# A change to a kernel

A Trainium2 kernel in raw Bass. Each change is traced through the code before it is run; then its result is given, and at the end why.

## The inputs

From the reference program:

~~~python
D_MODEL = 1024
BATCH = 1
SEQ = 512
DEPTH = 1
HEAD_DIM = 64
N_MIX_HEADS = D_MODEL // HEAD_DIM
HEADS_PER_MIXER = N_MIX_HEADS // 4
GROUP_WIDTH = HEADS_PER_MIXER * HEAD_DIM
Q_BLOCK = 128
MOBA_BLOCK = 256
MOBA_TOPK = 3
MLA_Q_RANK = D_MODEL // 4
MLA_KV_RANK = D_MODEL // 8
MLA_NOPE = HEAD_DIM
MLA_ROPE = HEAD_DIM // 2
MLA_V = HEAD_DIM
ROPE_THETA = 10000.0
DILATED_BRANCHES = ((128, 1), (512, 4), (2048, 16))
SWA_WINDOW = 128
SWA_KV_HEADS = 2
SWA_KV_WIDTH = SWA_KV_HEADS * HEAD_DIM
D_FF = 4 * D_MODEL
EPS = 1e-6
NEG = -1e30
COL_WIDTHS = (GROUP_WIDTH, GROUP_WIDTH, GROUP_WIDTH,
              MLA_Q_RANK, MLA_KV_RANK, MLA_ROPE,
              GROUP_WIDTH, GROUP_WIDTH, GROUP_WIDTH,
              GROUP_WIDTH, SWA_KV_WIDTH, SWA_KV_WIDTH)
IN_COLS = sum(COL_WIDTHS)
DEPTH_2 = 2
GRID_W = 64
CTX_LEN = 256
N_MIXERS = 4
NEG_INF = -1e30
F32 = jnp.float32
HY_ORDER = 2
HY_SHORT = 3
HY_EMB = 33
HY_FFN = 64
HY_FAST_DECAY = 0.3
HY_SLOW_DECAY = 1.5
SW_HQ = 16
def setup_inputs(seed=0):
    out = dict(first_inputs(seed))
    for name, value in second_inputs(seed + 1).items():
        if name != "x":
            out[name + "_2"] = value
    return out
def setup_inputs(seed=0):
    import zlib
    import numpy as np
    out = dict(_drawn_inputs(seed))
    spreads = {}
    factors = {'moba_q_g': 8.0,
     'moba_k_g': 8.0,
     'mla_qlat_g': 6.769,
     'mla_kvlat_g': 4.285,
     'mla_q_g': 6.448,
     'mla_k_g': 6.579,
     'dil_q_g': 8.0,
     'dil_k_g': 8.0,
     'swa_q_g': 8.0,
     'swa_k_g': 8.0,
     'swa_sinks': 200.0,
     'group_out_g': 3.55,
     'mlp_norm_g': 3.678,
     'ctx_2': 4.925,
     'ada_b_2': 3.053,
     'norm1_w_2': 8.0,
     'norm2_w_2': 40.684,
     'final_norm_w_2': 24.833,
     'hy_b_in_2': 7.391,
     'hy_short_b_2': 6.934,
     'hy_ffn_b1_2': 3.607,
     'hy_sin_freq_2': 8.0,
     'hy_b_out_2': 64.0,
     'sw_sink_2': 8.0,
     'c_ctx_2': 2.953}
    for name, (base, spread) in spreads.items():
        noise = np.random.default_rng([zlib.crc32(name.encode()), seed]).standard_normal(out[name].shape)
        drawn = base * np.exp(spread * noise) if base else spread * noise
        out[name] = jnp.asarray(drawn.astype(out[name].dtype))
    for name, factor in factors.items():
        out[name] = (out[name] * factor).astype(out[name].dtype)
    return out
~~~

## The kernel

This version passes the check below. Parts that the changes do not touch are left out, as marked.

~~~python
from contextlib import ExitStack
import numpy as np
import concourse.bass as bass
from concourse import mybir
ALU = mybir.AluOpType
ACT = mybir.ActivationFunctionType
F32 = mybir.dt.float32
F32R = mybir.dt.float32r
AX_X = mybir.AxisListType.X
P = 128
D = 1024
KD = D // P
SEQ = 512
CTX = 256
TOK = SEQ + CTX
LT, CT = SEQ // P, CTX // P
# ... lines 17 to 23 left out
N_EXP = 16
CAP_L, CAP_C = 2 * SEQ // N_EXP, 2 * CTX // N_EXP
NS = 3
CW = 512
# ... lines 28 to 54 left out
        self.handle = handle
        self.base = 0
    def at(self, n):
        return n + self.base
class Link:
    def __init__(self, eng, signal, start=0):
        self.eng, self.counter, self.start, self.n = eng, signal, start, 0
# ... lines 62 to 68 left out
        self.core, self.name = core, f"{name}{core.stages}"
        self.mem = ExitStack()
        self.used = []
    def sb(self, name, shape, dt=F32):
        return self.mem.enter_context(self.core.nc.sbuf_tensor(f"{self.name}_{name}", shape, dt))
    def ps(self, name, banks=1):
        return self.mem.enter_context(self.core.nc.psum_tensor(f"{self.name}_{name}", [P, banks * 512], F32))
    def counter(self, name, total):
        s = self.core.counter(name)
        self.used.append((s, total))
        return s
# ... lines 80 to 89 left out
        self.nc, self.ins, self.consts, self.ctx = nc, ins, consts, ctx
        self.counters = {}
        self.stages = 0
        sb = lambda n, s: ctx.enter_context(nc.sbuf_tensor(n, s, F32))
# ... lines 94 to 112 left out
    def counter(self, name):
        if name not in self.counters:
            self.counters[name] = Counter(self.ctx.enter_context(self.nc.semaphore(name)))
        return self.counters[name]
    def col(self, name, i=0, n=None):
        at, size = VEC_AT[name]
# ... lines 119 to 130 left out
        for dst, src in place(self.slot(n)):
# ... lines 132 to 154 left out
def setup_stage(core, mod):
    nc = core.nc
    with Stage(core, "setup") as st:
# ... lines 158 to 160 left out
        with st.run() as block:
            @block.sync
            def _(sp):
# ... lines 164 to 167 left out
                for i, loaded in enumerate(core.first_loaded):
                    part = slice(n * CW * i, n * CW * (i + 1))
# ... lines 170 to 188 left out
class Modulation:
    CHUNKS = 24
    def __init__(self, core, st):
        self.core = core
# ... lines 193 to 198 left out
    def part(self, st, n):
# ... lines 200 to 202 left out
        self.mod, self.core, self.n = mod, mod.core, n
# ... lines 204 to 210 left out
        core, r = self.core, self.first + i
# ... lines 212 to 239 left out
        core, end = self.core, self.first + self.n
# ... lines 241 to 244 left out
MOD_MLA, MOD_NORM_M, MOD_NORM_H, MOD_NORM_E, MOD_NORM_S, MOD_AXIAL, MOD_NORM_F = 5, 3, 4, 4, 2, 4, 2
class NormPart:
    def __init__(self, core, st, streams, fresh=False):
        self.core, self.streams, self.fresh = core, streams, fresh
# ... lines 249 to 265 left out
        core = self.core
# ... lines 267 to 291 left out
        nc, core = self.core.nc, self.core
# ... lines 293 to 312 left out
    def scale(self, dve, i, k):
# ... lines 314 to 316 left out
        return self.core.nc.vector.scalar_tensor_tensor(out=self.core.h[:, k, c0:c0 + n], in0=self.core.x[:, k, c0:c0 + n], scalar=self.gain[:, i, k:k + 1],
                                                        in1=self.spread_to[i][:, 0:n], op0=ALU.mult, op1=ALU.mult)
def norm_stage(core, name, streams, mod=None, mod_chunks=0, fresh=False, out=None):
    nc = core.nc
    h = core.h
    with Stage(core, name) as st:
        norm = NormPart(core, st, streams, fresh)
        scaled = st.counter("norm_scaled", KD * len(streams))
        part = mod.part(st, mod_chunks) if mod else None
# ... lines 326 to 366 left out
def product_stage(core, name, widths, tokens, tiles, move, by, take, then=None):
# ... lines 368 to 475 left out
def residual_stage(core, name, gate=None):
# ... lines 477 to 565 left out
def w_in_stage(core, cols, pairs):
# ... lines 567 to 573 left out
    with Stage(core, "w_in") as st:
# ... lines 575 to 625 left out
        with st.run() as block:
# ... lines 627 to 672 left out
            def _(act):
                def take(c, t):
                    act.wait_ge(w_used.handle, w_used.at(KD * (c + 1)))
                    act.wait_ge(rooted.handle, rooted.at(1))
                    nc.scalar.activation(cols[:, t, c * CW:c * CW + widths[c]], acc[(LT * c + t) % NB][:, 0:widths[c]], ACT.Copy,
                                         scale=col[:, 2, t:t + 1]).then_inc(kept["act"].handle, 1)
# ... lines 679 to 684 left out
                for c, width in enumerate(widths):
                    for k in range(KD):
# ... lines 687 to 712 left out
                        if f is not None and f % 2 == 0:
                            act.wait_ge(turned.handle, turned.at(f + 1))
                            act.wait_ge(gained.handle, gained.at(2))
                            nc.scalar.activation(pairs[:, f, :], small[:], ACT.Copy, scale=gain[:, PAIR_GAIN[f]:PAIR_GAIN[f] + 1]).then_inc(pair_kept["act"].handle, 1)
# ... lines 717 to 719 left out
            def _(dve):
# ... lines 721 to 727 left out
                for c, width in enumerate(widths):
                    for k in range(KD):
                        n = KD * c + k
                        if c == 0:
                            dve.wait_ge(h_high.handle, h_high.at(k + 1))
                            nc.vector.scalar_tensor_tensor(out=h_lo[:, k, :], in0=x[:, k, 0:SEQ], scalar=core.col("attn_norm_g", k, 1), in1=h_hi[:, k, :],
                                                           op0=ALU.mult, op1=ALU.subtract).then_inc(h_low.handle, 1)
                        dve.wait_ge(w_high.handle, w_high.at(n + 1))
                        nc.vector.tensor_tensor(w_lo[:, n % BUFS, 0:width], by_k(core.slot(n0 + c), width)[:, k, :], w_hi[:, n % BUFS, 0:width],
                                                ALU.subtract).then_inc(w_low.handle, 1)
# ... lines 738 to 776 left out
def mla_stage(core, cols, q, kf, v, turned_qk, mod, tables):
    nc, ins = core.nc, core.ins
    with Stage(core, "mla") as st:
# ... lines 780 to 788 left out
        pl = st.ps("pl")
        pq = [st.ps(f"pq{i}") for i in range(2)]
        pk = [st.ps(f"pk{i}") for i in range(2)]
        part = mod.part(st, MOD_MLA)
# ... lines 793 to 813 left out
        with st.run() as block:
            @block.sync
            def _(sp):
# ... lines 817 to 822 left out
                for dst, src in tables.loads:
                    sp.dma_start(dst, src).then_inc(tables.loaded.handle, 16)
# ... lines 825 to 856 left out
            def _(act):
# ... lines 858 to 866 left out
                for t in range(LT):
# ... lines 868 to 871 left out
                    nc.scalar.activation(v[:, t], up[:, :, HD:2 * HD], ACT.Copy, scale=root).then_inc(k_kept.handle, 1)
                act.wait_ge(q_kept.handle, q_kept.at(LT))
                nc.scalar.activation(square[:], q[:].rearrange("p t h w -> p (t h w)"), ACT.Square, scale=float(MLA_DIM) ** -0.5).then_inc(squared.handle, 1)
# ... lines 875 to 879 left out
                nc.scalar.activation(square[:], kf[:].rearrange("p t h w -> p (t h w)"), ACT.Square, scale=float(MLA_DIM) ** -0.5).then_inc(squared.handle, 1)
# ... lines 881 to 885 left out
                for n in range(0, 2 * HEADS, 2):
                    act.wait_ge(qk_turned.handle, qk_turned.at(n + 1))
                    nc.scalar.activation(turned_qk(n), pq[0][0:MLA_DIM, :], ACT.Copy, scale=MLA_DIM ** -0.5 if n < HEADS else 1.0).then_inc(qk_kept[0].handle, 1)
# ... lines 889 to 893 left out
            def _(dve):
                link = Link(dve, chain)
                for j, g in enumerate((core.col("mla_qlat_g", 0, 1), core.col("mla_qlat_g", 1, 1), core.col("mla_kvlat_g"))):
                    dve.wait_ge(turned.handle, turned.at(j + 1))
                    nc.vector.tensor_scalar(lat[:, j, :], pl[:], g, None, ALU.mult).then_inc(lat_kept.handle, 1)
# ... lines 899 to 935 left out
def pairs_stage(core, pairs, tables, out):
# ... lines 937 to 940 left out
    with Stage(core, "pairs") as st:
# ... lines 942 to 969 left out
        with st.run() as block:
# ... lines 971 to 1024 left out
            def _(dve):
# ... lines 1026 to 1039 left out
                def copy(d):
                    dve.wait_ge(turned[1].handle, turned[1].at(d + 1))
                    if d >= 2:
                        dve.wait_ge(weighed.handle, weighed.at(d - 1))
                    nc.vector.tensor_copy(pt[:, d % 2, 1, 0:width(d)], ps_t[1][:, 0:width(d)]).then_inc(copied[1].handle, 1)
# ... lines 1045 to 1065 left out
            def _(act):
# ... lines 1067 to 1073 left out
                def copy(d):
                    act.wait_ge(turned[0].handle, turned[0].at(d + 1))
                    if d >= 2:
                        act.wait_ge(weighed.handle, weighed.at(d - 1))
                    nc.scalar.copy(pt[:, d % 2, 0, 0:width(d)], ps_t[0][:, 0:width(d)]).then_inc(copied[0].handle, 1)
                def keep_spread(n):
                    act.wait_ge(spread.handle, spread.at(n + 1))
                    nc.scalar.copy(out[:, pairs[n].tile, :], ps_b[:]).then_inc(spread_kept.handle, 1)
# ... lines 1082 to 1089 left out
def turn_heads_stage(core, name, jobs):
    nc = core.nc
    with Stage(core, name) as st:
        bank = [st.ps(f"bank{i}", 2) for i in range(4)]
# ... lines 1094 to 1096 left out
        with st.run() as block:
# ... lines 1098 to 1107 left out
            def _(act):
                for i, (src, tiles, w, dst, scale) in enumerate(jobs):
                    if by[i] == "act":
                        act.wait_ge(turned.handle, turned.at(i + 1))
                        nc.scalar.activation(dst, bank[i % 4][0:w, 0:tiles * P], ACT.Copy, scale=scale).then_inc(kept["act"].handle, 1)
            @block.vector
            def _(dve):
                for i, (src, tiles, w, dst, scale) in enumerate(jobs):
                    if by[i] == "dve":
                        dve.wait_ge(turned.handle, turned.at(i + 1))
                        nc.vector.tensor_scalar(dst, bank[i % 4][0:w, 0:tiles * P], scale, None, ALU.mult).then_inc(kept["dve"].handle, 1)
def window_stage(core, q, k, v_of, band, sink, out):
# ... lines 1120 to 1126 left out
    with Stage(core, "window") as st:
# ... lines 1128 to 1131 left out
        part = st.sb("part", [P, 2, 2])
# ... lines 1133 to 1166 left out
        with st.run() as block:
# ... lines 1168 to 1238 left out
            def _(dve):
                def bias_far(d):
# ... lines 1241 to 1246 left out
                    for h in range(2):
                        nc.vector.tensor_tensor_reduce(s[:, d % 3, h, 0:CTX], ps_far[h][:, 0:CTX], none[:].to_broadcast([P, CTX]), -1.0,
                                                       low[:, 2 * n + h:2 * n + h + 1], ALU.add, ALU.min, part[:, d % 2, h:h + 1]).then_inc(far_topped.handle, 1)
                def bias_near(d):
# ... lines 1251 to 1254 left out
                    for h in range(2):
                        dve.wait_ge(far_topped.handle, far_topped.at(2 * d + h + 1))
                        nc.vector.tensor_tensor_reduce(s[:, d % 3, h, CTX:CTX + w], ps_near[h][:, 0:w], band[:, (lo - i + 1) * P:(hi - i + 1) * P], -1.0,
                                                       part[:, d % 2, h:h + 1], ALU.add, ALU.min, top[:, n, i, h:h + 1]).then_inc(topped.handle, 1)
# ... lines 1259 to 1291 left out
            def _(act):
                def exp(d):
                    n, i = step[d]
                    for h in range(2):
                        act.wait_ge(topped.handle, topped.at(2 * d + h + 1))
                        row = s[:, d % 3, h, 0:width(d)]
                        nc.scalar.activation(row, row, ACT.Exp, bias=top[:, n, i, h:h + 1], scale=-1.0, accum_out=total[:, n, i, h:h + 1]).then_inc(raised.handle, 1)
# ... lines 1299 to 1302 left out
                def copy(d):
                    if d >= 2:
                        act.wait_ge(weighed.handle, weighed.at(d - 1))
                    for h in range(2):
                        act.wait_ge(turned[h].handle, turned[h].at(d + 1))
                        nc.scalar.copy(pt[:, d % 2, h, 0:4 * P], ps_t[h][:]).then_inc(copied[h].handle, 1)
                def keep_spread(n):
                    act.wait_ge(spread.handle, spread.at(n + 1))
                    nc.scalar.copy(out[:, n, 0:SEQ], ps_b[:]).then_inc(spread_kept.handle, 1)
# ... lines 1312 to 1319 left out
def group_norm_stage(core, o):
    nc = core.nc
    G = 4
    with Stage(core, "groups") as st:
# ... lines 1324 to 1334 left out
        with st.run() as block:
# ... lines 1336 to 1339 left out
            def _(act):
                for g in range(G):
                    nc.scalar.activation(square[:, 2 * g, :], o[:, 2 * g, :], ACT.Square, scale=2.0).then_inc(squared[0].handle, 1)
# ... lines 1343 to 1411 left out
        for at, v_at, table, tile in ((A_Q, A_V, tables.moba, 0), (C_Q, C_V, tables.dil, 4)):
# ... lines 1413 to 1428 left out
TURNS = D // QC
# ... lines 1430 to 1439 left out
def hyena_stage(core, gate):
# ... lines 1441 to 1451 left out
    with Stage(core, "hyena") as st:
# ... lines 1453 to 1474 left out
        ctx = [st.ps(f"ctx{i}") for i in range(2)]
# ... lines 1476 to 1501 left out
        gated = st.counter("hy_gated", 2 * TURNS)
# ... lines 1503 to 1517 left out
        def await_item(eng, it, what, n):
            eng.wait_ge(ip_done.handle, ip_done.at(items.index((it, what, n)) + 1))
# ... lines 1520 to 1531 left out
        with st.run() as block:
            @block.sync
            def _(sp):
                core.used = n0 + 3 * TURNS
                for dst, src in ((net_z, core.consts["filter_z"]), (net_w1[:], ins["hy_ffn_w1_2"]), (net_w2[:], ins["hy_ffn_w2_2"]),
                                 (net_col[:, 0:1], ins["hy_ffn_b1_2"].unsqueeze(1)), (net_col[:, 1:2], ins["hy_ffn_b2_2"].unsqueeze(1)),
                                 (net_col[:, 2:3], ins["hy_sin_freq_2"][0].unsqueeze(1)), (net_col[:, 3:4], ins["hy_sin_freq_2"][1].unsqueeze(1))):
                    sp.dma_start(dst, src).then_inc(net_loaded.handle, 16)
# ... lines 1540 to 1554 left out
            def _(pe):
# ... lines 1556 to 1622 left out
                def outwards(it):
                    n = n0 + 4 + 3 * it if it < TURNS - 1 else n0 + 3 * TURNS - 1
                    core.await_chunk(pe, n)
                    pe.wait_ge(gated.handle, gated.at(it * 2 + 2))
# ... lines 1627 to 1649 left out
                for it in range(TURNS):
# ... lines 1651 to 1671 left out
                    pe.wait_ge(gated.handle, gated.at(it * 2 + 1))
# ... lines 1673 to 1707 left out
            def _(act):
                def keep_even(it, m0, e0):
                    for s in range(6):
                        act.wait_ge(sp_done.handle, sp_done.at(spec_at(it, m0 + s)))
                        act.wait_ge(sp_free.handle, sp_free.at(4 + spec_at(it, m0 + s - 2)))
                        nc.scalar.copy(even[:, s % 2, :], spec[(m0 + s) % 4][:, 0:QC]).then_inc(even_kept.handle, 1)
# ... lines 1714 to 1720 left out
                def weights_high(it, i):
                    if i in (0, 4):
                        core.await_chunk(act, chunk(it, i))
                    for half in range(2):
# ... lines 1725 to 1730 left out
                        nc.scalar.copy(w_hi[:, (2 * i + half) % W_BUFS], piece(core.slot(chunk(it, i)), i, 4 * half, 4)).then_inc(w_high.handle, 1)
                def keep_projection(it, i):
# ... lines 1733 to 1738 left out
                    nc.scalar.activation(raw(i)[:, SEQ + 3:UP - 1], bc[:, 0:CTX], ACT.Identity, bias=b).then_inc(raw_kept.handle, 1)
                    if i + 2 < NP:
                        weights_high(it, i + 2)
                def centre(it, i):
                    at = (i // 2) * KD + 2 * it + i % 2
                    act.wait_ge(raw_kept.handle, kept_at(it - 1, i))
                    nc.scalar.activation(u[:, i, 0:UP - 2], raw(i)[:, 1:UP - 1], ACT.Identity, bias=core.col("hy_short_b_2", at, 1),
                                         scale=core.col("hy_short_w_2", 24 + at, 1)).then_inc(centred.handle, 1)
                def turn_filters_round(it):
                    act.wait_ge(win_loaded.handle, win_loaded.at(64 * (it + 1)))
                    nc.scalar.activation(w3[64:P, :, 1, :], w3[64:P, :, 0, :], ACT.Identity, scale=-1.0).then_inc(turned_round.handle, 1)
                weights_high(-1, 0)
                for k in range(KD):
                    nc.scalar.copy(h_hi[:, k, :], h[:, k, :]).then_inc(h_high.handle, 1)
                weights_high(-1, 1)
                for i in range(NP):
# ... lines 1755 to 1757 left out
                    if i in (1, 3):
                        layer = i // 2
                        act.wait_ge(net_reduced.handle, net_reduced.at(layer + 1))
                        nc.scalar.activation((net_h1, h2[0:64])[layer], net_arg, ACT.Sin).then_inc(net_bent.handle, 1)
# ... lines 1762 to 1764 left out
                nc.scalar.copy(h2[64:P, SEQ + 1:TOK], h2[0:64, SEQ + 1:TOK]).then_inc(repeated.handle, 1)
# ... lines 1766 to 1769 left out
                for it in range(TURNS):
# ... lines 1771 to 1788 left out
                    if full:
# ... lines 1790 to 1794 left out
                        act.wait_ge(gated.handle, gated.at(it * 2 + 2))
# ... lines 1796 to 1798 left out
            def _(dve):
                link = Link(dve, chain)
                def weights_low(it, i, half):
                    dve.wait_ge(w_high.handle, w_high.at((it + 1) * 2 * NP + 2 * i + half + 1))
                    n = chunk(it, i)
                    nc.vector.tensor_tensor(piece(core.slot_low(n), i, 4 * half, 4), piece(core.slot(n), i, 4 * half, 4), w_hi[:, (2 * i + half) % W_BUFS],
                                            ALU.subtract).then_inc(w_low.handle, 1)
# ... lines 1806 to 1837 left out
                def gates(it, o):
                    for j in range(2):
# ... lines 1840 to 1852 left out
                        else:
                            last.then_inc(gated.handle, 1)
                            dve.wait_ge(gated.handle, gated.at(it * 2 + o + 1))
# ... lines 1856 to 1863 left out
                def add_out(it, j):
# ... lines 1865 to 1869 left out
                    nc.vector.scalar_tensor_tensor(out=x[:, j, SEQ:TOK], in0=bc[:, 0:CTX], scalar=gate[1][:, j:j + 1], in1=x[:, j, SEQ:TOK], op0=ALU.mult, op1=ALU.add).then_inc(ip_dve.handle, 1)
                def sine_argument(layer):
                    dve.wait_ge(net_done.handle, net_done.at(layer + 1))
# ... lines 1873 to 1883 left out
                for k in range(KD):
                    dve.wait_ge(h_high.handle, h_high.at(k + 1))
                    nc.vector.tensor_tensor(h_lo[:, k, :], h[:, k, :], h_hi[:, k, :], ALU.subtract).then_inc(h_low.handle, 1)
# ... lines 1887 to 1910 left out
                for it in range(TURNS):
# ... lines 1912 to 1946 left out
                    for j in range(KD):
                        add_out(it, j)
                        if it + 1 < TURNS - 1 and j < 2:
                            weights_low(it + 1, j, 0)
                            weights_low(it + 1, j, 1)
                        if full and 2 <= j < 5:
# ... lines 1953 to 1959 stand in the diff
    E = N_EXP
    W, C0 = (3 * E, 2 * E) if ctx else (E, 0)
    with Stage(core, "route") as st:
        tok_hi = st.sb("tok_hi", [P, LT, D], F32R)
        tok_lo = st.sb("tok_lo", [P, LT, D], F32R)
# ... lines 1965 to 1967 left out
        pick_l = st.sb("pick_l", [P, LT, E, CAP_L], F32R)
        assert core.reserved == (1 if ctx else 0)
        if ctx:
            lent = core.slot(core.used + NS - 1)
            own_gates = lent[0:2 * E, 0:D]
            tok_ctx_hi, tok_ctx_lo = ([sp_l[:, 4 * i + 2 * t:4 * i + 2 * t + 2, :].rearrange("p a n -> p (a n)") for t in range(CT)] for i in range(2))
            pick_c = st.sb("pick_c", [P, CT, E, CAP_C], F32R)
            gated_c = lent[:, D:D + CT * E * CAP_C].rearrange("p (t e s) -> p t e s", t=CT, e=E)
        else:
            own_gates = st.sb("own_gates", [2 * E, D])
# ... lines 1978 to 1983 left out
        aff_parts = st.sb("aff_parts", [P, LT, 2, E], F32R)
        top = st.sb("top", [P, tiles])
        total = st.sb("total", [P, tiles])
# ... lines 1987 to 1993 stand in the diff
        bank = [st.ps(f"bank{i}") for i in range(4)]
        halves = [(t, j) for t in range(tiles) for j in range(2)]
        home = bank + bank + [pr[:, 512:1024], pr[:, 0:512], pl, pr[:, 512:1024]]
# ... lines 1997 to 2017 left out
        gathered = st.counter("route_gathered", ng)
        kept = [st.counter("route_kept_act", ng // 2), st.counter("route_kept_dve", ng // 2)]
# ... lines 2020 to 2026 stand in the diff
        spread_kept = [st.counter("route_spread_act", len(scatters) // 2), st.counter("route_spread_dve", len(scatters) // 2)]
        chain = st.counter("dve_chain", 0)
        spans = [(0, SEQ)] + ([(SEQ, CTX)] if ctx else [])
# ... lines 2030 to 2032 left out
        with st.run() as block:
            @block.sync
            def _(sp):
                sp.dma_start(router[:, :, 0:E], ins["moe_router_2"][layer].rearrange("(k p) e -> p k e", p=P)).then_inc(loaded.handle, 16)
                sp.dma_start(number[:], core.consts["slot_number"]).then_inc(loaded.handle, 16)
                if not ctx:
                    for i, (_, e, half) in enumerate(KEPT_DOWN):
                        w = ins["moe_down"][layer * N_EXP + e, half].rearrange("p (c q n) -> p c q n", c=4, n=CTX)
# ... lines 2041 to 2044 left out
                        for c in range(4):
                            sp.dma_start(kept_down(core, i, c, kept_own), w[:, c]).then_inc(kept_loaded.handle, 16)
            @block.gpsimd
            def _(pool):
                nc.gpsimd.memset(router[:, :, E:2 * E], 0.0)
                nc.gpsimd.memset(aff[:], 0.0)
                nc.gpsimd.memset(unit[:], 1.0)
                nc.gpsimd.memset(one[0:W, :], 1.0).then_inc(cleared.handle, 1)
            @block.tensor
            def _(pe):
# ... lines 2055 to 2096 left out
                for t in range(LT):
                    last = nc.tensor.transpose(pa[:, t * W:(t + 1) * W], pos[0:W, t * P:(t + 1) * P], core.ident[0:W, 0:W])
# ... lines 2099 to 2113 left out
                for c in range(2):
                    for t in range(LT):
                        last = nc.tensor.matmul(pr[0:2 * E, c * 512:(c + 1) * 512], aff_parts[:, t].rearrange("p a e -> p (a e)"),
                                                pick_l[:, t, 8 * c:8 * c + 8, :].rearrange("p e s -> p (e s)"), start=(t == 0), stop=(t == LT - 1))
# ... lines 2118 to 2120 left out
                for i in range(nl, ng):
                    pe.wait_ge(kept[i % 2].handle, kept[i % 2].at((i - 4) // 2 + 1))
                    for t in range(CT):
# ... lines 2124 to 2130 stand in the diff
                for i, (s, j) in enumerate(scatters):
                    if i >= 4:
# ... lines 2133 to 2140 stand in the diff
                d, c, s = gathers[i]
                if s == "l":
                    return xe_l[:, 8 * c:8 * c + 8, d, :], bank[i % 4][:].rearrange("p (e s) -> p e s", s=CAP_L)
                return xe_c[:, :, d, :], bank[i % 4][:].rearrange("p (e s) -> p e s", s=CAP_C)
            def place(i):
                s, j = scatters[i]
                return (sp_l[:, j, :], bank[i % 4][:]) if s == "l" else (sp_c[:, j, :], bank[i % 4][:, 0:CTX])
            @block.scalar
            def _(act):
                def high(i):
# ... lines 2151 to 2153 left out
                    nc.scalar.copy(dst[:, j * 512:(j + 1) * 512], home[i][:, 0:512]).then_inc(tok_kept.handle, 1)
# ... lines 2155 to 2162 left out
                nc.scalar.copy(aff_parts[:, :, 0, :], aff[:, :, 0:E]).then_inc(aff_high.handle, 1)
# ... lines 2164 to 2166 left out
                for i in range(0, ng, 2):
                    act.wait_ge(gathered.handle, gathered.at(i + 1))
                    dst, src = keep(i)
                    nc.scalar.copy(dst, src).then_inc(kept[0].handle, 1)
                    if ctx and i == 6:
                        high(11)
                act.wait_ge(gates_found.handle, gates_found.at(1))
                for odd in range(2):
                    for half in range(2):
                        nc.scalar.copy(gate_rows[64 * half:64 * half + 64, :].rearrange("p (j o) -> p o j", o=2)[:, odd, :],
                                       pl[64 * odd:64 * odd + 64, 0:E // 2]).then_inc(gates_kept.handle, 1)
                for i in range(0, len(scatters), 2):
# ... lines 2179 to 2184 stand in the diff
                    t, j = halves[i]
                    dve.wait_ge(tok_kept.handle, tok_kept.at(i + 1))
                    hi, lo = (tok_hi[:, t], tok_lo[:, t]) if t < LT else (tok_ctx_hi[t - LT], tok_ctx_lo[t - LT])
                    o = slice(j * 512, (j + 1) * 512)
                    nc.vector.tensor_tensor(lo[:, o], home[i][:, 0:512], hi[:, o], ALU.subtract).then_inc(tok_split.handle, 1)
# ... lines 2190 to 2200 left out
                logits = pl[:, 0:tiles * E].rearrange("p (t e) -> p t e", e=E)
                link(nc.vector.tensor_reduce(top[:], logits, AX_X, ALU.max))
                nc.vector.tensor_tensor(soft[:], logits, top[:].unsqueeze(2).to_broadcast([P, tiles, E]), ALU.subtract).then_inc(shifted.handle, 1)
# ... lines 2204 to 2207 left out
                if ctx:
                    nc.vector.tensor_tensor(aff[:, 0:CT, C0:C0 + E], soft[:, LT:tiles, :], total[:, LT:tiles].unsqueeze(2).to_broadcast([P, CT, E]), ALU.mult)
# ... lines 2210 to 2214 left out
                src = sel
                for r in range(CAP_L // 8):
# ... lines 2217 to 2219 left out
                    src = work
# ... lines 2221 to 2231 left out
                nc.vector.tensor_tensor(aff_parts[:, :, 1, :], aff[:, :, 0:E], aff_parts[:, :, 0, :], ALU.subtract).then_inc(aff_split.handle, 1)
# ... lines 2233 to 2238 left out
                for i in range(1, ng, 2):
# ... lines 2240 to 2244 left out
                    dst, src = keep(i)
                    nc.vector.tensor_copy(dst, src).then_inc(kept[1].handle, 1)
                    if ctx and i == 9:
                        low(11)
                if ctx:
                    for t in range(CT):
                        last = nc.vector.tensor_tensor(gated_c[:, t], pick_c[:, t].bitcast(F32), aff_of("c", t).unsqueeze(2).to_broadcast([P, E, CAP_C]), ALU.mult)
                    last.then_inc(gated.handle, 1)
# ... lines 2253 to 2256 left out
                for i in range(1, len(scatters), 2):
                    dve.wait_ge(spread.handle, spread.at(i + 1))
                    dst, src = place(i)
                    nc.vector.tensor_copy(dst, src).then_inc(spread_kept[1].handle, 1)
                n_links.append(link.n)
        st.used = [(s, n) if s is not chain else (chain, n_links[0]) for s, n in st.used]
# ... lines 2263 to 2274 left out
def kept_down(core, i, c, own):
# ... lines 2276 to 2278 left out
    if n < 6:
        return core.h[:].rearrange("p k n -> p (k n)")[:, D * n:D * (n + 1)].rearrange("p (q n) -> p q n", n=CTX)
    return core.x[:, 4 * (n - 6):4 * (n - 5), SEQ:TOK]
def expert_chunks(core, layer, ctx):
    def place(what, e, i):
        w = core.ins[f"moe_{what}"]
        return lambda slot: [(slot[:], w[layer * N_EXP + e, i])]
    return [place(*c) for c in ring_order(ctx)]
SCATTER_TWO = (("gu", 2), ("down", 0), ("down", 1))
def scatter_plan(ctx, spare, more):
    plan, ready = [], []
    last = len(EXPERT_ORDER) - 1
    owner = {}
    def bank(banks):
        b = min(banks, key=lambda b: owner.get(b, -1))
        owner[b] = len(plan)
        return b
    for n, (what, e, i) in enumerate(EXPERT_ORDER):
        ready = [(wait - 1, item) for wait, item in ready]
        for _ in range(2 if (what, i) in SCATTER_TWO else 0) if ctx else range(1):
            if ready and ready[0][0] <= 0 and n != last:
                plan.append((n, *ready.pop(0)[1], bank(spare)))
        if what == "down" and i == DOWN_CHUNKS - 1:
            if e % 2 == 1:
                ready += [(2, ("l", e // 2, d)) for d in range(KD)]
            if ctx and e % 4 == 3:
                ready += [(2, ("c", e // 4, d)) for d in range(KD)]
# ... lines 2306 to 2312 stand in the diff
    E = N_EXP
    at = {item: n for n, item in enumerate(ring_order(ctx))}
    streams = ("l", "c") if ctx else ("l",)
    with Stage(core, "experts") as st:
        if not ctx:
            st.sb("kept_own", [P, 4, D])
        act_l = st.sb("act_l", [P, FH])
        hid_l = st.sb("hid_l", [P, FH])
        turn_l = st.sb("turn_l", [P, 4, 2, CAP_L])
        if ctx:
            act_c = st.sb("act_c", [P, FQ])
# ... lines 2324 to 2329 stand in the diff
        pg_l, pu_l, py_l, pt = st.ps("pg_l"), st.ps("pu_l"), st.ps("py_l"), st.ps("pt")
        if ctx:
            pg_c, pu_c, py_c = st.ps("pg_c"), st.ps("pu_c"), st.ps("py_c")
            banks, spare, more = [st.ps("psc"), pt, pg_l, pu_l, pg_c, pu_c], [0, 1], [2, 3, 4, 5]
        else:
            banks, spare, more = [st.ps(f"psc{i}") for i in range(3)] + [pg_l, pu_l], [0, 1, 2], [3, 4]
# ... lines 2336 to 2341 left out
        y_kept = {s: st.counter(f"ex_y_kept_{s}", E) for s in streams}
        y_seen = st.counter("ex_y_seen", E)
        y_rested = st.counter("ex_y_rested", E)
# ... lines 2345 to 2350 stand in the diff
                return
            eng.wait_ge(core.freed.handle, n0 + at[item] + 1)
        def scattered_of(s, group):
            return scattered.at(place[s, group, KD - 1] + 1)
        with st.run() as block:
# ... lines 2356 to 2361 left out
            def _(pe):
                def gate_up(e, i):
                    w = core.slot(n0 + at["gu", e, i])[:].rearrange("p (k m n) -> p k m n", k=2, m=2)
                    some = [(kk, m) for kk in range(2) for m in range(2)]
                    def lat():
                        for kk, m in some:
                            k = 2 * i + kk
                            for half in range(2):
                                last = nc.tensor.matmul((pg_l, pu_l)[m][64 * half:64 * half + 64, :], xe_l[:, e, k, :], w[:, kk, m, FH * half:FH * (half + 1)],
# ... lines 2371 to 2408 left out
                def turn_lat(e):
                    pe.wait_ge(hid_made["l"].handle, hid_made["l"].at(e + 1))
                    if ctx:
                        here = [j for j, item in enumerate(plan) if item[4] == 1 and item[0] < at["gu", e + 1, 0] ] if e + 1 < E else [j for j, item in enumerate(plan) if item[4] == 1 and item[0] < at["down", e, 0]]
# ... lines 2413 to 2419 left out
                def turn_ctx(e):
                    pe.wait_ge(hid_made["c"].handle, hid_made["c"].at(e + 1))
                    pe.wait_ge(turn_kept["l"].handle, turn_kept["l"].at(e + 1))
                    for c in range(2):
# ... lines 2424 to 2433 stand in the diff
                    before = [j for j in range(m) if plan[j][4] == bank]
                    if before:
                        pe.wait_ge(added.handle, added.at(before[-1] + 1))
                    if s == "l":
                        for part in (y_high, y_low):
# ... lines 2439 to 2445 stand in the diff
                    if (what, e, i) in at:
                        core.await_chunk(pe, n0 + at[what, e, i])
                    else:
                        pe.wait_ge(kept_loaded.handle, kept_loaded.at(16 * 4 * len(KEPT_DOWN)))
                    if what == "gu":
# ... lines 2451 to 2458 left out
                    else:
                        if i == 0:
# ... lines 2461 to 2464 left out
                            for s in streams:
                                pe.wait_ge(turn_kept[s].handle, turn_kept[s].at(e + 1))
                                if e:
                                    pe.wait_ge(y_kept[s].handle, y_kept[s].at(e))
                            if e:
                                pe.wait_ge(y_rested.handle, y_rested.at(e))
# ... lines 2471 to 2475 left out
            def _(act):
                def silu(e):
                    await_used(act, ("gu", e, GU_CHUNKS - 1))
# ... lines 2479 to 2485 left out
                def keep_turned(e):
                    act.wait_ge(turned["l"].handle, turned["l"].at(e + 1))
                    nc.scalar.copy(turn_l[:].rearrange("p c h s -> p (c h s)"), pt[:]).then_inc(turn_kept["l"].handle, 1)
                    if ctx:
                        act.wait_ge(turned["c"].handle, turned["c"].at(e + 1))
                        nc.scalar.copy(turn_c[:].rearrange("p c q s -> p (c q s)"), pt[:, 0:FQ]).then_inc(turn_kept["c"].handle, 1)
                def keep_y(e):
                    await_used(act, ("down", e, DOWN_CHUNKS - 1))
                    if e:
                        act.wait_ge(y_rested.handle, y_rested.at(e))
                    nc.scalar.copy(y_whole[:], py_l[:]).then_inc(y_seen.handle, 1)
                    act.wait_ge(y_seen.handle, y_seen.at(e + 1))
                    if e >= 4:
                        act.wait_ge(scattered.handle, scattered_of("l", e // 2 - 2))
                    rows = slice((e % 2) * CAP_L, (e % 2 + 1) * CAP_L)
                    nc.scalar.copy(y_high[rows, e // 2 % 2, 0:FH], y_whole[0:CAP_L, :])
# ... lines 2502 to 2512 stand in the diff
                        keep_y(e - 1)
                    keep_turned(e)
                keep_y(E - 1)
            @block.vector
            def _(dve):
                def product(e):
                    for s in streams:
# ... lines 2520 to 2523 left out
                        if s == "l":
                            nc.vector.scalar_tensor_tensor(out=v, in0=a, scalar=gate_rows[:, e:e + 1], in1=u, op0=ALU.mult, op1=ALU.mult).then_inc(hid_made[s].handle, 1)
                        else:
                            nc.vector.tensor_tensor(v, a, u, ALU.mult).then_inc(hid_made[s].handle, 1)
                def rest_of_y(e):
                    dve.wait_ge(y_seen.handle, y_seen.at(e + 1))
                    if e >= 4:
                        dve.wait_ge(scattered.handle, scattered_of("l", e // 2 - 2))
                    rows = slice((e % 2) * CAP_L, (e % 2 + 1) * CAP_L)
                    for half in range(2):
# ... lines 2534 to 2539 stand in the diff
                        dve.wait_ge(added.handle, added.at(m - KD + 1))
                    c0, n, j = (0, SEQ, 0) if s == "l" else (SEQ, CTX, 1)
                    nc.vector.scalar_tensor_tensor(out=x[:, d, c0:c0 + n], in0=banks[bank][:, 0:n], scalar=gate[j][:, d:d + 1], in1=x[:, d, c0:c0 + n],
                                                   op0=ALU.mult, op1=ALU.add).then_inc(added.handle, 1)
                m = 0
                for n, (what, e, i) in enumerate(EXPERT_ORDER):
                    if what == "gu" and i == GU_CHUNKS - 1:
# ... lines 2547 to 2552 stand in the diff
def moe(core, layer, ctx, gate):
    with Stage(core, "moe") as st:
# ... lines 2555 to 2568 stand in the diff
    with Stage(core, "axial") as st:
        rope = st.sb("rope", [P, 2, LT, 32])
        tmp = [st.sb(f"tmp{i}", [P, 4, H, 32]) for i in range(2)]
# ... lines 2572 to 2574 left out
        part = ada.part(st, MOD_AXIAL)
        with st.run() as block:
# ... lines 2577 to 2583 left out
            def _(pe):
                for i in range(MOD_AXIAL):
                    part.step(pe, i)
            @block.scalar
            def _(act):
                for i in range(MOD_AXIAL):
                    part.keep_row(act, i)
# ... lines 2591 to 2617 left out
        lat, both = list(range(LT)), list(range(LT + CT))
# ... lines 2619 to 2631 left out
        at = layer * 48 + i * KD
# ... lines 2633 to 2653 left out
        core = Core(nc, ins, consts, ctx)
# ... lines 2655 to 2765 left out
    for (name, _), part in zip((row for rows in VEC_ROWS for row in rows), cols):
        at, n = VEC_AT[name]
# ... lines 2768 to 2810 left out
~~~

## The check

Each version is built for the chip and then run in the instruction-level simulator with its race detector on. The run must end, and the outputs must be finite and agree with the reference within bounds. A version can fail by a data race, a semaphore race, a deadlock, NaN or inf, wrong values, a read of memory that it has not written, or a refusal by the build. The simulator fills memory that was never written with NaN and refuses most reads of bytes that still belong to an earlier tile.

## Change 1, to the kernel above

~~~diff
--- before.py
+++ after.py
@@ -1953,7 +1953,7 @@
                             convolve(it + 1, j)
                 links.append(link.n)
         st.used = [(s, n) if s is not chain else (chain, links[0]) for s, n in st.used]
-def route_stage(core, layer, ctx, xe_l, xe_c, sp_l, sp_c, gate_rows, kept_loaded, kept_own):
+def route_stage(core, layer, ctx, xe_l, xe_c, sp_l, sp_c, gate_rows, gate_c, kept_loaded, kept_own):
     nc, ins = core.nc, core.ins
     tiles = LT + (CT if ctx else 0)
     cols = tiles * P
@@ -1987,7 +1987,7 @@
         best = st.sb("best", [W, 8])
         at = st.sb("at", [P, LT, W])
         warm = st.sb("warm", [1, 1])
-        unit = st.sb("unit", [2 * E, 1])
+        unit = st.sb("unit", [P, 1])
         pl = st.ps("logits")
         pr = st.ps("by_expert", 2)
         pa = st.ps("places")
@@ -2020,7 +2020,7 @@
         gated = st.counter("route_gated", 1) if ctx else None
         gates_met = st.counter("route_gates_met", 1)
         gates_owned = st.counter("route_gates_owned", 1)
-        gates_found = st.counter("route_gates_found", 1)
+        gates_found = st.counter("route_gates_found", 2 if ctx else 1)
         gates_kept = st.counter("route_gates_kept", 4)
         scatters = [("l", j) for j in range(E // 2)] + ([("c", j) for j in range(E // 4)] if ctx else [])
         spread = st.counter("route_spread", len(scatters))
@@ -2124,7 +2124,7 @@
                         gather(i, t)
                 pe.wait_ge(gates_owned.handle, gates_owned.at(1))
                 for j in range(E // 2):
-                    last = nc.tensor.matmul(pl[:, j:j + 1], own_gates[:, j * P:(j + 1) * P], unit[:], start=True, stop=True)
+                    last = nc.tensor.matmul(pl[:, j:j + 1], own_gates[:, j * P:(j + 1) * P], unit[0:2 * E], start=True, stop=True)
                 last.then_inc(gates_found.handle, 1)
                 for i in (0, 1):
                     pe.wait_ge(kept[i].handle, kept[i].at(ng // 2))
@@ -2133,8 +2133,13 @@
                         pe.wait_ge(spread_kept[i % 2].handle, spread_kept[i % 2].at((i - 4) // 2 + 1))
                     if s == "c" and j == 0:
                         pe.wait_ge(gated.handle, gated.at(1))
+                        for g in range(E // 4):
+                            for t in range(CT):
+                                last = nc.tensor.matmul(pa[:, g:g + 1], gated_c[:, t, 4 * g:4 * g + 4, :].rearrange("p e s -> p (e s)"), unit[:],
+                                                        start=(t == 0), stop=(t == CT - 1))
+                        last.then_inc(gates_found.handle, 1)
                     for t in range(LT if s == "l" else CT):
-                        src = pick_l[:, t, 2 * j:2 * j + 2, :].bitcast(F32) if s == "l" else gated_c[:, t, 4 * j:4 * j + 4, :]
+                        src = (pick_l[:, t, 2 * j:2 * j + 2, :] if s == "l" else pick_c[:, t, 4 * j:4 * j + 4, :]).bitcast(F32)
                         last = nc.tensor.transpose(bank[i % 4][:, t * P:(t + 1) * P], src.rearrange("p e s -> p (e s)"), core.ident[:])
                     last.then_inc(spread.handle, 1)
             def keep(i):
@@ -2179,6 +2184,9 @@
                     act.wait_ge(spread.handle, spread.at(i + 1))
                     dst, src = place(i)
                     nc.scalar.copy(dst, src).then_inc(spread_kept[0].handle, 1)
+                if ctx:
+                    act.wait_ge(gates_found.handle, gates_found.at(2))
+                    nc.scalar.copy(gate_c[:], pa[:, 0:E // 4])
             @block.vector
             def _(dve):
                 def low(i):
@@ -2306,7 +2314,7 @@
     for _, item in ready:
         plan.append((last, *item, bank(spare + more)))
     return plan
-def experts_stage(core, layer, ctx, xe_l, xe_c, sp_l, sp_c, gate_rows, gate, kept_loaded, kept_own):
+def experts_stage(core, layer, ctx, xe_l, xe_c, sp_l, sp_c, gate_rows, gate_c, gate, kept_loaded, kept_own):
     nc = core.nc
     n0 = core.used
     x = core.x
@@ -2324,6 +2332,8 @@
             hid_c = st.sb("hid_c", [P, FQ])
             turn_c = st.sb("turn_c", [P, 2, 4, CAP_C])
             y_c = st.sb("y_c", [P, 2, D])
+            y_c_high = st.sb("y_c_high", [P, D], F32R)
+            y_c_low = st.sb("y_c_low", [P, D], F32R)
         y_whole = st.sb("y_whole", [P, FH], F32R)
         y_high = st.sb("y_high", [P, 2, D], F32R)
         y_low = st.sb("y_low", [P, 2, D], F32R)
@@ -2345,6 +2355,9 @@
         scattered = st.counter("ex_scattered", len(plan))
         added = st.counter("ex_added", len(plan))
         kept_used = None if ctx else st.counter("ex_kept_used", len(KEPT_DOWN))
+        if ctx:
+            gated_high = st.counter("ex_gated_high", E // 4)
+            gated_low = st.counter("ex_gated_low", E // 4)
         def await_used(eng, item):
             if item not in at:
                 eng.wait_ge(kept_used.handle, kept_used.at(KEPT_DOWN.index(item) + 1))
@@ -2424,10 +2437,11 @@
                         last = nc.tensor.transpose(pt[:, c * P:(c + 1) * P], hid_c[:, c * P:(c + 1) * P], core.ident[:])
                     last.then_inc(turned["c"].handle, 1)
                 def scatter(m, s, group, d, bank):
-                    if d == 0:
-                        pe.wait_ge(y_kept[s].handle, y_kept[s].at((2 if s == "l" else 4) * (group + 1)))
-                        if s == "l":
-                            pe.wait_ge(y_rested.handle, y_rested.at(2 * (group + 1)))
+                    if d == 0 and s == "l":
+                        pe.wait_ge(y_kept[s].handle, y_kept[s].at(2 * (group + 1)))
+                        pe.wait_ge(y_rested.handle, y_rested.at(2 * (group + 1)))
+                    if d == 0 and s == "c":
+                        pe.wait_ge(gated_low.handle, gated_low.at(group + 1))
                     if ctx and bank == 1:
                         e_turned = max(e for e in range(E) if e + 1 == E and plan[m][0] >= at["down", e, 0] or e + 1 < E and plan[m][0] >= at["gu", e + 1, 1])
                         pe.wait_ge(turn_kept["c"].handle, turn_kept["c"].at(e_turned + 1))
@@ -2439,7 +2453,8 @@
                             last = nc.tensor.matmul(banks[bank][:], part[:, group % 2, d * P:(d + 1) * P], sp_l[:, group, :].bitcast(F32R),
                                                     start=(part is y_high), stop=(part is y_low))
                     else:
-                        last = nc.tensor.matmul(banks[bank][:, 0:CTX], y_c[:, group % 2, d * P:(d + 1) * P], sp_c[:, group, :], start=True, stop=True)
+                        for part in (y_c_high, y_c_low):
+                            last = nc.tensor.matmul(banks[bank][:, 0:CTX], part[:, d * P:(d + 1) * P], sp_c[:, group, :], start=(part is y_c_high), stop=(part is y_c_low))
                     last.then_inc(scattered.handle, 1)
                 m = 0
                 for n, (what, e, i) in enumerate(EXPERT_ORDER):
@@ -2502,11 +2517,17 @@
                     nc.scalar.copy(y_high[rows, e // 2 % 2, FH:D], y_whole[CAP_L:P, :]).then_inc(y_kept["l"].handle, 1)
                     if ctx:
                         if e >= 8:
-                            act.wait_ge(scattered.handle, scattered_of("c", e // 4 - 2))
+                            act.wait_ge(gated_low.handle, gated_low.at(e // 4 - 1))
                         rows = slice((e % 4) * CAP_C, (e % 4 + 1) * CAP_C)
                         for q in range(4):
                             last = nc.scalar.copy(y_c[rows, e // 4 % 2, FQ * q:FQ * (q + 1)], py_c[CAP_C * q:CAP_C * (q + 1), 0:FQ])
                         last.then_inc(y_kept["c"].handle, 1)
+                        if e % 4 == 3:
+                            g = e // 4
+                            act.wait_ge(y_kept["c"].handle, y_kept["c"].at(4 * (g + 1)))
+                            if g:
+                                act.wait_ge(scattered.handle, scattered_of("c", g - 1))
+                            nc.scalar.activation(y_c_high[:], y_c[:, g % 2, :], ACT.Copy, scale=gate_c[:, g:g + 1]).then_inc(gated_high.handle, 1)
                 for e in range(E):
                     silu(e)
                     if e:
@@ -2534,6 +2555,12 @@
                         part = slice(64 * half, 64 * half + 64)
                         last = nc.vector.tensor_tensor(y_low[rows, e // 2 % 2, FH * half:FH * (half + 1)], py_l[part, :], y_whole[part, :], ALU.subtract)
                     last.then_inc(y_rested.handle, 1)
+                def rest_of_ctx(g):
+                    dve.wait_ge(gated_high.handle, gated_high.at(g + 1))
+                    if g:
+                        dve.wait_ge(scattered.handle, scattered_of("c", g - 1))
+                    nc.vector.scalar_tensor_tensor(out=y_c_low[:], in0=y_c[:, g % 2, :], scalar=gate_c[:, g:g + 1], in1=y_c_high[:],
+                                                   op0=ALU.mult, op1=ALU.subtract).then_inc(gated_low.handle, 1)
                 def add(m, s, group, d, bank):
                     dve.wait_ge(scattered.handle, scattered.at(m + 1))
                     if m >= KD:
@@ -2547,6 +2574,10 @@
                         product(e)
                     if what == "down" and i == DOWN_CHUNKS - 1:
                         rest_of_y(e)
+                        if ctx and e == E - 1:
+                            rest_of_ctx(e // 4)
+                    if ctx and what == "gu" and i == 0 and e % 4 == 1 and e > 1:
+                        rest_of_ctx(e // 4 - 1)
                     while m < len(plan) and plan[m][0] == n:
                         add(m, *plan[m][1:])
                         m += 1
@@ -2555,14 +2586,15 @@
         xe_l = st.sb("xe_l", [P, N_EXP, KD, CAP_L])
         sp_l = st.sb("sp_l", [P, N_EXP // 2, SEQ], F32R)
         gate_rows = st.sb("gate_rows", [P, N_EXP])
-        sp_c = st.sb("sp_c", [P, N_EXP // 4, CTX]) if ctx else None
+        sp_c = st.sb("sp_c", [P, N_EXP // 4, CTX], F32R) if ctx else None
+        gate_c = st.sb("gate_c", [P, N_EXP // 4]) if ctx else None
         spare = core.h[:].rearrange("p k n -> p (k n)")[:, 0:N_EXP * KD * CAP_C]
         xe_c = spare.rearrange("p (e k s) -> p e k s", e=N_EXP, k=KD) if ctx else None
         kept_loaded = None if ctx else st.counter("moe_kept_loaded", 16 * 4 * len(KEPT_DOWN))
         with core.nc.sbuf_tensor(f"{st.name}_kept_own", [P, 4, D // CTX, CTX], F32) as kept_own:
             pass
-        route_stage(core, layer, ctx, xe_l, xe_c, sp_l, sp_c, gate_rows, kept_loaded, kept_own)
-        experts_stage(core, layer, ctx, xe_l, xe_c, sp_l, sp_c, gate_rows, gate, kept_loaded, kept_own)
+        route_stage(core, layer, ctx, xe_l, xe_c, sp_l, sp_c, gate_rows, gate_c, kept_loaded, kept_own)
+        experts_stage(core, layer, ctx, xe_l, xe_c, sp_l, sp_c, gate_rows, gate_c, gate, kept_loaded, kept_own)
 def axial_rope_stage(core, cols, ada, band):
     nc = core.nc
     H = 20
~~~

### Trace

1. The hunks, in order.
   - `route_stage` takes `gate_c`.
   - `unit` grows from `[2 * E, 1]` to `[P, 1]`.
   - `route_gates_found` totals 2 with ctx.
   - The `pl` matmuls read `unit[0:2 * E]`.
   - Before the first "c" scatter, PE runs 4x2 matmuls into `pa[:, 0:4]`. The "c" transposes now read `pick_c` bitcast to F32.
   - ACT copies `pa[:, 0:E // 4]` to `gate_c` after its scatter copies.
   - Experts gain `y_c_high` and `y_c_low` (F32R `[P, D]`) and the counters `gated_high` and `gated_low`, 4 each.
   - The PE "c" scatter waits on `gated_low` and runs two F32R matmuls.
   - ACT `keep_y` waits on `gated_low` for `y_c` reuse and makes `y_c_high`.
   - DVE gains `rest_of_ctx`, called at ("gu", 5/9/13, 0) and at the last down of expert 15.
   - `sp_c` becomes F32R, and `gate_c` is `[P, 4]`.

2. `unit`. The pool queue runs `memset(unit[:], 1.0)`, then `memset(one[0:W, :], 1.0).then_inc(cleared...)`. All 128 partitions are now filled. The `router` and `aff` memsets already span 128 partitions under that same final increment. The Trainium skill's GPSIMD page says each core takes its instructions in turn and completion needs all eight cores, so the increment covers `unit`. The PE wait on `cleared` is in left-out lines; PE needs it for `router` as well, long before `pa` is reused.

3. The `pa` matmuls. E=16, CAP_C = 2*256/16 = 32, CT=2. The stationary operand is `gated_c[:, t, 4g:4g+4, :]`, 128 columns by 128 token rows; the moving operand is `unit` `[128,1]`; both are fp32.
   - g=0 writes column 0 with start at t=0 and stop at t=1; g=3 ends on column 3.
   - Could the start of g=1 spoil g=0? It clears accumulate bits, not data, and g=0 is complete by then.
   - Row (e%4)*32+s receives the affinity of the one chosen token, since the other products are zero.

4. Is `pa` free? PE put the transposed places there earlier, LT*48 = 192 columns. They feed the picks, and `gated_c` is made by DVE from `pick_c`. PE waits `gated.at(1)` before the new writes. `home` lists `bank`, `pr` and `pl`, never `pa`. The exact read of `pa` is left out, but the printed dependency puts it ahead of `gated`.

5. `gates_found`. PE increments at the `pl` group and later at the `pa` group. ACT's first wait needs 1, and only the first increment can come first on PE. Its second wait needs 2 and stands after the scatter copies, which do not depend on it. PE never waits for `gate_c`, so no cycle arises.

6. The `gate_c` copy carries no increment, and DVE reads it in the next stage. Is anything between? The copy is inside route's `st.run()` block, and the readers are in the experts block. Other stages also leave final outputs without a printed in-stage wait, such as the last `kept` of `turn_heads_stage`. The body of `run` is left out. If it only waited on counters, this copy would escape, so a residual doubt stays here.

7. `sp_c`. `place` writes one-hot rows, 0 or 1, through ACT and DVE copies into an F32R tile, as for `sp_l`; these values survive rounding. The transposes read `.bitcast(F32)` against the F32 identity. The scatter then has F32R on both sides. `gated_c` in the lent slot is now last read earlier on PE than before, so its lifetime only shortens.

8. Expert values. ACT writes `y_c_high = round(y_c * gate)`, and DVE writes `y_c * gate - y_c_high`. Both use a `[P,1]` scalar. Rows of `y_c` are `(e % 4) * CAP_C`, matching `gate_c` and `sp_c`. Two matmuls with start on high and stop on low sum them in `banks[bank][:, 0:CTX]`. The arithmetic equals the old weighted scatter.

9. `y_c` reuse. At e=8 (group 2, half 0) ACT waits `gated_low` >= 8//4-1 = 1, which is `rest_of_ctx(0)` finished. At e=12 it waits for 2. ACT's own read of that half precedes `gated_high`, which DVE awaited. PE no longer reads `y_c`, so the removed scatter wait has no remaining reader to protect.

10. `y_c_high` and `y_c_low` reuse. For g=1 both ACT and DVE wait `scattered_of("c", 0)`, the d=7 matmuls. PE reached those only after `gated_low` >= 1, hence after DVE read `y_c_high`. The RAW on ACT is held by `y_kept["c"].at(4 * (g + 1))`: 4 at g=0, 16 at g=3, with four experts incrementing once each.

11. Deadlock at g=0? DVE stops at ("gu",5,0) for `gated_high` 1. ACT makes it in `keep_y(3)`, after `silu(4)`, needing down 3 and `y_rested` 3. The order list itself is left out; ACT's sequence silu(e), keep_y(e-1), keep_turned(e) places down 3 about gu 4. DVE's earlier trips serve all of that.

12. The plan, taking six chunks per expert with two scatters at gu 2, down 0 and down 1.
    - l1 and c0 become ready after down 3. l1 takes gu5.2, down 4 and gu6.2; c0 takes down 5, gu7.2 and down(6,0).
    - PE's first c0 scatter thus comes after DVE's gu(5,0) call.
    - For g=1, DVE at gu(9,0) needs c0 d=7, already planned at down(6,0).
    - The pattern repeats every four experts, so c2 ends near down(14,0).

13. The last trip. `rest_of_ctx(3)` follows `rest_of_y(15)` and needs ACT's final `keep_y(15)`, which needs l5 and c2 scattered, both before the last index. The leftover l6, l7 and c3 scatters may wait on `added`, which DVE supplies after `rest_of_ctx(3)`. ACT needs none of those leftovers, so the suspected ring opens.

14. Space. `y_c_high` and `y_c_low` add 8 KiB to experts. Beyond the shared tiles, experts then hold about 43 KiB: y_c 8, y_high 8, y_low 8, the new pair 8, and about 11 of smaller tiles. The ctx route stage, with the same shared tiles, already holds tok_hi 16, tok_lo 16, pick_l 16 and pick_c 4, 52 KiB before its smaller tiles. So the growth stays under the route peak, which itself gains only `gate_c`, 16 bytes. Two more semaphores are named; the total in use is not printed.

15. Weighing. No printed line yields a wrong value, a cycle or an unordered reuse. The riskiest new access is the read of `gate_c` in experts after an unsignalled ACT copy, closed by the end of the route stage's block. The forecast is a pass, with small doubt over that boundary and the tight route allocation.

Verdict before the run: it passes the check (chance of passing: 80 in 100).

### Result

The version passed the check. It also gave the right result on a Trainium2 chip.

## Why change 1 passed

A near version failed with a data race:

~~~text
PsumBankConflict: PSUM bank conflict (core 0): PE WRITE(route18_logits) and the earlier Activation READ(route18_logits) both use PSUM bank 0, partitions 0-31, and nothing orders them: the earlier instruction is Activation instruction #800 and engine PE is only synchronized with Activation instructions through #798.
Prior Instruction I-11002 : ACT TensorCopy out=[dt.float32@moe17_gate_rows_set+1024:[[16, 64], [2, 8]]] in=[dt.float32@route18_logits_set:[[512, 64], [1, 8]]]  update:S[route_gates_kept]++1
[cut]
~~~

From that version to this one:

~~~diff
--- before.py
+++ after.py
@@ -2129,14 +2129,14 @@
                 for i in (0, 1):
                     pe.wait_ge(kept[i].handle, kept[i].at(ng // 2))
-                if ctx:
-                    pe.wait_ge(gated.handle, gated.at(1))
-                    for j in range(E // 4):
-                        for t in range(CT):
-                            last = nc.tensor.matmul(pl[:, E // 2 + j:E // 2 + j + 1], gated_c[:, t, 4 * j:4 * j + 4, :].rearrange("p e s -> p (e s)"), unit[:],
-                                                    start=(t == 0), stop=(t == CT - 1))
-                    last.then_inc(gates_found.handle, 1)
                 for i, (s, j) in enumerate(scatters):
                     if i >= 4:
                         pe.wait_ge(spread_kept[i % 2].handle, spread_kept[i % 2].at((i - 4) // 2 + 1))
+                    if s == "c" and j == 0:
+                        pe.wait_ge(gated.handle, gated.at(1))
+                        for g in range(E // 4):
+                            for t in range(CT):
+                                last = nc.tensor.matmul(pa[:, g:g + 1], gated_c[:, t, 4 * g:4 * g + 4, :].rearrange("p e s -> p (e s)"), unit[:],
+                                                        start=(t == 0), stop=(t == CT - 1))
+                        last.then_inc(gates_found.handle, 1)
                     for t in range(LT if s == "l" else CT):
                         src = (pick_l[:, t, 2 * j:2 * j + 2, :] if s == "l" else pick_c[:, t, 4 * j:4 * j + 4, :]).bitcast(F32)
@@ -2181,11 +2181,11 @@
                         nc.scalar.copy(gate_rows[64 * half:64 * half + 64, :].rearrange("p (j o) -> p o j", o=2)[:, odd, :],
                                        pl[64 * odd:64 * odd + 64, 0:E // 2]).then_inc(gates_kept.handle, 1)
-                if ctx:
-                    act.wait_ge(gates_found.handle, gates_found.at(2))
-                    nc.scalar.copy(gate_c[:], pl[:, E // 2:E // 2 + E // 4])
                 for i in range(0, len(scatters), 2):
                     act.wait_ge(spread.handle, spread.at(i + 1))
                     dst, src = place(i)
                     nc.scalar.copy(dst, src).then_inc(spread_kept[0].handle, 1)
+                if ctx:
+                    act.wait_ge(gates_found.handle, gates_found.at(2))
+                    nc.scalar.copy(gate_c[:], pa[:, 0:E // 4])
             @block.vector
             def _(dve):
~~~

The easiest place to break was where PE writes the context gates. They need a PSUM target that no other engine is still reading, and no printed PE wait names `gates_kept`. The near version wrote `pl[:, E // 2 + j:E // 2 + j + 1]` straight after the `kept` waits and `gated`. None of those waits covers ACT's four copies out of `pl` into `gate_rows`, which increment `gates_kept`. The message names that pair: a PE write of `route18_logits` against the ACT read of the same tensor, with PE synchronized only through ACT instruction #798 while the read is #800. The columns differ (8 onward against 0 to 7), but the bank and partitions 0-31 are shared. The Trainium skill's PSUM page states the rule: two engines on one bank and quadrant collide even at disjoint columns, so guarding goes by bank.

This version writes `pa[:, g:g + 1]`, a tensor of its own that neither `home` nor those copies touch. The block also stands after eight "l" scatters, behind `pe.wait_ge(spread_kept[i % 2].handle, ...)`. ACT issues its scatter copies after the `gates_kept` copies, and the PSUM page calls ScalarE's queue strict FIFO. ACT reads `pa` only after `gates_found.at(2)`.

The trace in hindsight. The forecast was right. Steps 4 and 5 decided it: `pa` is outside `home`, and the second `gates_found` increment guards its read. Step 4 did not name the hazard it avoids, ACT's `gate_rows` copies still reading `pl`.

The count in step 14 holds: at `[P, 2, D]` and `[P, D]` with 4-byte elements the large tiles are 8 KiB each and 8 for the pair. The smaller ones are 2 KiB each for `act_l`, `hid_l`, `turn_l` and `y_whole` and 1 KiB each for `act_c`, `hid_c` and `turn_c`, which makes 11, with `FH` a half and `FQ` a quarter of `D` as the copies in `keep_y` show.

Steps 2, 4, 6 and 12 rested on left-out lines: the `cleared` wait, the earlier `pa` reader, the body of `run`, the chunk order. The pass settles the `gate_c` boundary, the semaphore total and space.

To carry over. When PE gains a matmul into an existing PSUM tensor, list every other engine's reads and writes of that bank, columns aside, and find what puts each before or after the write.
